# Transformer layer with differential attention, mLSTM, feed-forward, prompt and sample tokens

A Trainium2 kernel in Tile, and a series of changes to it. Each change is traced through the code, then its result is given.

The kernel keeps the activations in `self.X`, 128 partitions by eight chunks by 544 tokens, and streams weights through the `raw` and `wt` pools. In `mix`, `run(project(...))` projects one half of a head's q, k or v at a time and calls `side.step()` after each half; a step resumes the active generators of the queues `prep`, `attn`, `ml`, `mls` and `smp`, and a queue's width bounds how many are active. `attn_block` forms scores on TensorE into `aux` PSUM tiles, applies bias and softmax on VectorE and ScalarE through `L` tiles, transposes, and multiplies by `vt`. `ml_head` and `ml_sample_head` use the same small pools, with sample states in `cs` tiles and masked values in `vb`. Order comes from the traced accesses of each tile and from the slots of each tag.

## The kernel

This version passes the check below. Parts that the changes do not touch are left out, as marked.

~~~python
import math
from contextlib import ExitStack
import numpy as np
import concourse.bass as bass
import concourse.tile as tile
from concourse import mybir
from concourse.bass import IndirectOffsetOnAxis
F32 = mybir.dt.float32
F32R = mybir.dt.float32r
I32 = mybir.dt.int32
AF = mybir.ActivationFunctionType
ALU = mybir.AluOpType
AX = mybir.AxisListType
PSUM = bass.MemoryType.PSUM
D = 1024
SEQ = 512
NB = 8
NT = 4
NS = NB * NT
T = SEQ + NS
HA = 288
HB = T - HA
BLOCKS = (((0, 128), (128, 128), (256, 32)), ((288, 128), (416, 128)))
PAST = 512
PAGE = 128
NPG = PAST // PAGE
H = 4
DH = 128
DQ = 64
FFN = 2816
KT = D // 128
KF = FFN // 128
LATE = 10
WK = 4
A_STEPS = 5
KEPT = 3
TAIL = 3
SETUP = "t00 t01 t02 t03 t04 h00 h01 a00 h02 a01 t05 h03 a02 t06 t07 w00 m04 h04 w04 w10 d03 h05 a05 m14 h06 w14 d04 a06 h07 a07 t10 t11 m04 t12 m14 w20 w24 h10 d10 m21 t13 h11 d11 m21 t14 h12 d12 m21 t15 h13 d13 m21 t16 h14 d14 m21 t17 h15 d15 m21 h16 d16 m21 h17 d17 m21 s01"
MLX = 1
NQ = 2
GSTEP = 2
AHEAD = 3
NBK = 32
MAXD = 128
EPS = 1e-6
NEG = -1.0e30
LAM0 = 0.8 - 0.6 * math.exp(-0.3 * 0)
def _bucket(n):
    n = np.maximum(n, 0)
    me = NBK // 2
    ratio = np.maximum(n, me).astype(np.float32) / np.float32(me)
    large = me + (np.log(ratio).astype(np.float32) / np.float32(math.log(MAXD / me))
                  * np.float32(NBK - me)).astype(np.int32)
    return np.where(n < me, n, np.minimum(large, NBK - 1))
class _Pack:
    def __init__(self):
        self.cols = {}
        self.parts = []
        self.w = 0
    def add(self, name, a):
        a = np.asarray(a, np.float32)
        self.cols[name] = (self.w, a.shape[0], a.shape[1])
        self.parts.append((self.w, a))
        self.w += a.shape[1]
    def array(self):
        out = np.zeros((128, self.w), np.float32)
        for o, a in self.parts:
            out[:a.shape[0], o:o + a.shape[1]] = a
        return out
def _constants():
    P = np.arange(128)
# ... lines 72 to 99 left out
    su.add("rstm", np.tile(s[None, :] % NT != 0, (H, 1)))
    su.add("rsta", np.tile(np.where(s[None, :] % NT == 0, NEG, 0.0), (H, 1)))
# ... lines 102 to 109 left out
class _Side:
    def __init__(self):
        self.queues = {}
        self.active = {}
        self.width = {}
    def queue(self, name, width):
        self.queues[name] = []
        self.active[name] = []
        self.width[name] = width
    def add(self, name, gen):
        self.queues[name].append(gen)
# ... lines 121 to 128 left out
    def drain_queue(self, name):
        while self.queues[name] or self.active[name]:
            self.step()
    def drain(self):
        while any(self.queues.values()) or any(self.active.values()):
            self.step()
def _take(gen, n):
    for _ in range(n):
        next(gen)
def _run(*gens):
    while gens:
        gens = [g for g in gens if next(g, StopIteration) is not StopIteration]
class _Builder:
    def __init__(self, tc, ins, outs, ctx):
        self.tc = tc
        self.nc = tc.nc
        self.i = ins
        self.o = outs
        self.ctx = ctx
        self.cb, self.cm, self.cs = _constants()
    def cols(self, half):
        return slice(0, HA) if half == 0 else slice(HA, T)
    def hw(self, half):
        return HA if half == 0 else HB
    def load_raw(self, src, cols):
        nk = src.shape[1]
        t = self.raw.tile([128, 8, 256], F32, name="raw")
        self.nc.sync.dma_start(out=t[:, 0:nk, 0:cols], in_=src)
        return t
# ... lines 158 to 168 left out
    def w_tiles(self, pool=None):
        return [(pool or self.wt).tile([128, WK, 128], F32R, name=name) for name in ("wh", "wl")]
# ... lines 171 to 179 left out
    def mmh(self, ps, w, hs, half):
        hh, hl = hs[half][:2]
        return self.mm3(ps, w, lambda k: hh[:, k, :], lambda k: hl[:, k, :], 0, True, KT)
    def acc_tile(self, half):
        return self.acc.tile([128, 512], F32, name="acc")[:, 0:self.hw(half)]
    def smp_tile(self, half):
        return self.smp.tile([128, 512], F32, name="smp")[:, 0:self.hw(half)]
    def ps_tile(self):
        return self.aux.tile([128, 512], F32, name="aux")
    def table(self):
        self.tc.keep_in_program_order(self.nc.scalar.preload_act_table_set("natural_log_exp_and_others"))
    def rstd_act(self, src, dim, out):
        nc = self.nc
        n = out.shape[0]
        nc.scalar.activation(out=out, in_=src, func=AF.Ln, scale=1.0 / dim, bias=self.eps[0:n, 0:1])
        nc.scalar.activation(out=out, in_=out, func=AF.Exp, scale=-0.5)
    def rstd(self, ss, n, out):
        ps = self.ps_tile()
        self.nc.tensor.matmul(ps[:, 0:n], lhsT=self.ones, rhs=ss, start=True, stop=True)
        self.rstd_act(ps[:, 0:n], D, out)
    def h_tiles(self, half):
        n = self.hw(half)
        return [self.h8.tile([128, KT, HA], F32R, name="h8")[:, :, 0:n] for _ in range(2)]
    def h_high(self, half, k, gi, hh, xk=None):
        xk = self.X[:, k, self.cols(half)] if xk is None else xk
        self.nc.scalar.activation(out=hh[:, k, :], in_=xk, func=AF.Copy, scale=self.gain[:, gi * KT + k:gi * KT + k + 1])
    def h_low(self, half, k, gi, hh, hl, xk=None):
        xk = self.X[:, k, self.cols(half)] if xk is None else xk
        self.nc.vector.scalar_tensor_tensor(out=hl[:, k, :], in0=xk, scalar=self.gain[:, gi * KT + k:gi * KT + k + 1],
                                            in1=hh[:, k, :].bitcast(F32), op0=ALU.mult, op1=ALU.subtract)
    def h_sums(self, hs, half):
        nc = self.nc
        n = self.hw(half)
        ss = self.tmp.tile([128, HA], F32, name="ssp%d" % half, bufs=1)[:, 0:n]
        for k in range(KT):
            sq = ss if k == 0 else self.tmp.tile([128, HA], F32, name="sq", bufs=3)[:, 0:n]
# ... lines 216 to 220 left out
    def rs(self, hs, half):
        hh, hl, ss, r = hs[half]
        if r is None:
            r = self.rp.tile([128, HA], F32, name="r%d" % half)[:, 0:self.hw(half)]
            self.rstd(ss, self.hw(half), r)
            hs[half] = (hh, hl, ss, r)
        return r
    def post_tiles(self, pool, name):
        self.yt = [pool.tile([128, KT, HA], F32, name=name)[:, :, 0:self.hw(half)] for half in range(2)]
        self.ssp = [self.tmp.tile([128, HA], F32, name="ssp%d" % half, bufs=1)[:, 0:self.hw(half)] for half in range(2)]
    def post_evac(self, ps, m, half, gi, first, hold=False):
# ... lines 232 to 234 left out
        sq = ss if first else self.tmp.tile([128, HA], F32, name="sqe")[:, 0:self.hw(half)]
# ... lines 236 to 240 left out
    def bridge_rstd(self, half):
        r = self.tmp.tile([128, HA], F32, name="rpost", bufs=1)[:, 0:self.hw(half)]
        self.rstd(self.ssp[half], self.hw(half), r)
        return r
# ... lines 245 to 265 left out
    def ffn_views(self, li):
        return [self.i[n][0, li].rearrange("(k p) m -> p k m", p=128)
                for n in ("ffn_w_gate", "ffn_w_up", "ffn_w_down")]
    def ffn_first(self, li, between=None):
        raws = [self.raw.tile([128, 8, 256], F32, name="raw") for _ in range(2)]
# ... lines 271 to 291 left out
    def u_tiles(self, li, ctx):
        up = ctx.enter_context(self.tc.tile_pool(name="u%d" % li, bufs=1))
        fp = ctx.enter_context(self.tc.tile_pool(name="ft%d" % li, bufs=2))
        return up.tile([128, KF, T], F32R, name="uh%d" % li), self.u_rows(up, li, 0, KF - LATE), fp
    def u_rows(self, pool, li, m0, m1):
        t = pool.tile([128, m1 - m0, T], F32R, name="ul%d_%d" % (li, m0))
        return [t[:, m, :] for m in range(m1 - m0)]
    def ffn(self, li, hs, ws, gpost, finish, before=None, u=None, lead=None, done=None):
# ... lines 300 to 302 left out
        def weight():
            return ready.pop(0) if ready else next(gen)
        with ExitStack() as ctx:
            uh, ul, fp = u or self.u_tiles(li, ctx)
            sgs = {}
            def gate_out(pg, m, half, early=False):
                n = self.hw(half)
                sg = fp.tile([128, HA], F32, name="sg", bufs=3)[:, 0:n]
                nc.vector.tensor_tensor(out=sg, in0=pg, in1=self.rs(hs, half), op=ALU.mult)
                if early:
                    t = self.tmp.tile([128, HA], F32, name="sqe")[:, 0:n]
# ... lines 314 to 320 left out
            def upper_out(pu, m, half):
                sl = self.cols(half)
                sg = sgs.pop((m, half))
                uu = fp.tile([128, HA], F32, name="uu", bufs=1)[:, 0:self.hw(half)]
# ... lines 325 to 328 left out
            def gate(m, half, w):
                pg = self.acc_tile(half)
                _run(self.mmh(pg, w, hs, half))
                gate_out(pg, m, half)
            def upper(m, half, w):
                pu = self.acc_tile(half)
                _run(self.mmh(pu, w, hs, half))
                upper_out(pu, m, half)
# ... lines 337 to 366 left out
            ul.extend(self.u_rows(ctx.enter_context(self.tc.tile_pool(name="ul%d" % li, bufs=1)), li, KF - LATE, KF))
# ... lines 368 to 375 left out
            def tiles(m):
                cs = slice(m * 128, m * 128 + 128)
                ra = self.raw.tile([128, 16, 128], F32, name="raw")
                nc.sync.dma_start(out=ra, in_=wd[:, 0:16, cs])
                rb = self.raw.tile([128, 16, 128], F32, name="raw")
                nc.sync.dma_start(out=rb[:, 0:6, :], in_=wd[:, 16:22, cs])
                for k0, nk in groups:
                    yield k0, self.split(ra[:, k0:] if k0 < 16 else rb[:, k0 - 16:], nk, 0)
            def product(m, halves, ws, hold=False):
                ps = [self.acc_tile(half) for half in halves]
                for k0, w in ws:
# ... lines 387 to 420 left out
    def memory(self):
        nc, tc, ec = self.nc, self.tc, self.ctx.enter_context
        self.per = ec(tc.tile_pool(name="per", bufs=1))
        self.h8 = ec(tc.tile_pool(name="h8", bufs=4))
        self.raw = ec(tc.tile_pool(name="raw", bufs=2))
        self.wt = ec(tc.tile_pool(name="wt", bufs=24 // WK))
        self.tmp = ec(tc.tile_pool(name="tmp", bufs=2))
        self.rp = ec(tc.tile_pool(name="rp", bufs=1))
        self.acc = ec(tc.tile_pool(name="accp", bufs=3, space=PSUM))
        self.aux = ec(tc.tile_pool(name="auxp", bufs=3, space=PSUM))
        self.smp = ec(tc.tile_pool(name="smpp", bufs=2, space=PSUM))
        per = self.per
        self.X = per.tile([128, KT, T], F32, name="X")
        self.base = per.tile([128, self.cb.w], F32, name="base")
        self.ident = self.base[:, 0:128]
        self.gain = per.tile([128, 48], F32, name="gain")
        self.ones = per.tile([128, 128], F32, name="ones")
        nc.vector.memset(self.ones, 1.0)
        self.eps = per.tile([128, 1], F32, name="eps")
        nc.vector.memset(self.eps, EPS)
    def setup(self):
# ... lines 442 to 447 left out
        early = self.tc.tile_pool(name="early", bufs=1)
        pool = early.__enter__()
        xt = pool.tile([128, 5, D], F32, name="xt")
        gt = pool.tile([48, 128], F32, name="gt")
# ... lines 452 to 457 left out
        def second():
            for b, (t0, n) in enumerate(BLOCKS[1]):
                n0 = min(t0 + n, SEQ) - t0
                nc.sync.dma_start(out=xt[0:n0, 3 + b, :], in_=xp[t0:t0 + n0, :])
            nc.sync.dma_start(out=xt[n0:n0 + NS, 4, :], in_=xs)
# ... lines 463 to 478 left out
        def parts(half, k):
            hh, hl = hs[half][:2]
            self.h_high(half, k, 0, hh, xps[half, k])
            self.h_low(half, k, 0, hh, hl, xps[half, k])
        def copy(half, k, f):
            f(out=self.X[:, k, self.cols(half)], in_=xps.pop((half, k)))
        def sums(*halves):
            _run(*(self.h_sums(hs, half) for half in halves))
# ... lines 487 to 489 left out
        def split(a, k0):
            w[a].extend(self.split(first[a % 2][:, k0:], WK, a // 2 * 128))
        def step(a, n):
            _take(products[a], n)
# ... lines 494 to 518 left out
    def mix_consts(self, mp, gk):
        nc = self.nc
        i = self.i
        self.mc = mp.tile([128, self.cm.w], F32, name="mixc")
        nc.sync.dma_start(out=self.mc, in_=i["c_mix"])
        w = self.cs.cols["oh"][0]
        sc = gk.tile([128, w], F32, name="setupc")
        nc.sync.dma_start(out=sc, in_=i["c_setup"][:, 0:w])
        lq = gk.tile([2, 2, DQ], F32, name="lq")
        nc.gpsimd.dma_start(out=lq[:, 0, :], in_=i["lam_q"][0])
        nc.gpsimd.dma_start(out=lq[:, 1, :], in_=i["lam_k"][0])
        self.hg = mp.tile([128, 2], F32, name="hg")
        nc.gpsimd.dma_start(out=self.hg[:, 0:1], in_=i["attn_norm"].rearrange("o d -> d o"))
        nc.gpsimd.dma_start(out=self.hg[:, 1:2], in_=i["mlstm_norm"].rearrange("o d -> d o"))
        pt = gk.tile([128, NB * NPG], I32, name="pt")
# ... lines 534 to 536 left out
        def mcv(name):
            o, r, w = self.cm.cols[name]
            return self.mc[0:r, o:o + w]
        def scv(name):
            o, r, w = self.cs.cols[name]
            return sc[0:r, o:o + w]
        self.mcv, self.scv = mcv, scv
        rows = gk.tile([128, 2], I32, name="rows")
        nc.vector.tensor_copy(out=rows, in_=scv("rows"))
        self.strip = mp.tile([128, H, 256], F32, name="strip")
# ... lines 547 to 549 left out
        self.sbias = mp.tile([128, 256], F32, name="sbias")
# ... lines 551 to 553 left out
        lp = gk.tile([2, DQ], F32, name="lp")
        le = gk.tile([2, 1], F32, name="le")
# ... lines 556 to 561 left out
        self.nlam = mp.tile([128, 1], F32, name="nlam")
        nc.vector.tensor_scalar(out=self.nlam, in0=ps[:, 0:1], scalar1=-1.0, scalar2=-LAM0, op0=ALU.mult, op1=ALU.add)
        self.lamsel = mp.tile([128, 1], F32, name="lamsel")
# ... lines 565 to 567 left out
        ptf = gk.tile([128, NB * NPG], F32, name="ptf")
        nc.vector.tensor_copy(out=ptf, in_=pt)
        nc.vector.tensor_scalar(out=ptf, in0=ptf, scalar1=float(PAGE), scalar2=mcv("pcol"), op0=ALU.mult, op1=ALU.add)
        self.idx = mp.tile([128, NB * NPG], I32, name="idx")
        nc.vector.tensor_copy(out=self.idx, in_=ptf)
    def bias_new(self, mp):
        self.sbnew = mp.tile([128, 2, NS], F32, name="sbnew")
# ... lines 575 to 579 left out
    def gate_weights(self):
        nc = self.nc
        win = self.i["w_in"][0].rearrange("(k p) m -> p k m", p=128)
        raw = self.rp.tile([128, 8, 8], F32, name="raw_gates")
        nc.sync.dma_start(out=raw, in_=win[:, :, 28 * 128:28 * 128 + 8])
        w = []
        for k0 in range(0, KT, WK):
            wh = self.wt.tile([128, WK, 128], F32R, name="wh")
# ... lines 588 to 605 left out
    def gates(self, mp, gk, ig, lf):
# ... lines 607 to 609 left out
        bg = gk.tile([H, 2], F32, name="bg")
        nc.gpsimd.dma_start(out=bg, in_=i["b_gates"][0].rearrange("a h -> h a"))
        m0 = gk.tile([H, NB], F32, name="m0")
# ... lines 613 to 615 left out
        e = gk.tile([H, T], F32, name="e")
# ... lines 617 to 621 left out
        m = gk.tile([H, T], F32, name="m")
# ... lines 623 to 625 left out
        S = slice(SEQ, T)
# ... lines 627 to 629 left out
        d0 = gk.tile([H, NS], F32, name="d0")
        d1 = gk.tile([H, NS], F32, name="d1")
# ... lines 632 to 634 left out
        t8 = gk.tile([H, NB], F32, name="t8")
# ... lines 636 to 639 left out
        ml = gk.tile([H, NB], F32, name="ml")
        nc.vector.tensor_copy(out=ml, in_=m[:, S].rearrange("h (b t) -> h b t", b=NB)[:, :, NT - 1])
        nc.gpsimd.dma_start(out=self.o["m_sample"][0].rearrange("b h -> h b"), in_=ml)
        row_r = gk.tile([H, T], F32, name="row_r")
        w = gk.tile([H, T], F32, name="row_w")
# ... lines 645 to 654 left out
        ce = gk.tile([36, T], F32, name="ce")
# ... lines 656 to 658 left out
        self.rw = mp.tile([36, 2, SEQ], F32R, name="rw")
# ... lines 660 to 664 left out
        self.sel36 = mp.tile([36, H, 128], F32R, name="sel36")
# ... lines 666 to 673 left out
        self.ccol = mp.tile([128, 4, H], F32, name="ccol")
        nc.vector.tensor_copy(out=self.ccol, in_=pv[:, :, 0:H])
        self.ecol = mp.tile([128, 4, H], F32, name="ecol")
        nc.vector.tensor_copy(out=self.ecol, in_=pv[:, :, 32:32 + H])
        cs = gk.tile([NS, H], F32, name="ccols")
        nc.vector.tensor_copy(out=cs, in_=ps[0:NS, 144:144 + H])
        ex = gk.tile([H, 3, H, NS], F32, name="ex")
        dl = self.scv("delta").rearrange("a (h t) -> a h t", h=H)
        es = gk.tile([H, NS], F32, name="es")
# ... lines 683 to 689 left out
        self.sw = mp.tile([128, H, NS], F32, name="sw")
        nc.vector.tensor_copy(out=self.sw, in_=ps[:, 128:256].rearrange("p (h t) -> p h t", h=H))
        self.ecs = mp.tile([128, 1], F32, name="ecs")
        nc.vector.tensor_copy(out=self.ecs, in_=ps[:, 256:257])
        ds = mp.tile([NS, H, NS], F32, name="ds")
# ... lines 695 to 699 left out
        wl_ = gk.tile([NS, H, NS], F32, name="wlast")
        nc.vector.tensor_tensor(out=wl_, in0=ds, in1=self.scv("lastm").unsqueeze(1).to_broadcast([NS, H, NS]), op=ALU.mult)
        self.wss = mp.tile([NS, H], F32, name="wss")
        nc.vector.tensor_reduce(out=self.wss, in_=wl_, axis=AX.X, op=ALU.add)
        nst = gk.tile([NS, 128], F32, name="nst")
# ... lines 705 to 707 left out
        self.ncol = mp.tile([128, NS], F32, name="ncol")
        nc.vector.tensor_copy(out=self.ncol, in_=ps[:, 0:NS])
    def w_in_tile(self, mt):
        win = self.i["w_in"][0].rearrange("(k p) m -> p k m", p=128)
        return self.split(self.load_raw(win[:, :, mt * 128:mt * 128 + 128], 128), KT, 0)
    def proj_half(self, w, hs, dst, half, scale):
        ps = self.acc_tile(half)
        _run(self.mmh(ps, w, hs, half))
        self.proj_out(ps, hs, dst, half, scale)
# ... lines 717 to 723 left out
    def proj_to(self, w, hs, dst, scale):
        for half in range(2):
            self.proj_half(w, hs, dst, half, scale)
            yield
    def tok_major(self, src, dst):
        nc = self.nc
        ps = self.ps_tile()
        for b in range(4):
            nc.tensor.transpose(ps[:, b * 128:b * 128 + 128], src[:, b * 128:b * 128 + 128], self.ident)
        nc.scalar.copy(out=dst, in_=ps.rearrange("p (b d) -> p b d", b=4))
    def head_out(self, y, rows, which):
        nc = self.nc
        ps = self.ps_tile()
        nc.tensor.transpose(ps[:, 0:128], y, self.ident)
        nc.vector.tensor_scalar(out=rows, in0=ps[:, 0:128], scalar1=self.hg[:, which:which + 1], scalar2=None, op0=ALU.mult)
    def attn_head(self, h, k, v, side):
        nc = self.nc
        hd = self.hd
        kt = hd.tile([128, 4, 128], F32, name="kt")
        vt = hd.tile([128, 4, 132], F32, name="vt")
        for qb in range(4):
            side.add("attn", self.attn_block(h, qb, self.X[:, 4 + h, :], k, vt))
        self.tok_major(v, vt[:, :, 0:128])
        nc.gpsimd.dma_start(out=self.o["v_prompt"][0, 0].rearrange("(b p) h d -> p b h d", p=128)[:, :, h, :],
                            in_=vt[:, :, 0:128])
        yield
        self.tok_major(k, kt)
        nc.gpsimd.dma_start(out=self.o["k_prompt"][0, 0].rearrange("(b p) h d -> p b h d", p=128)[:, :, h, :], in_=kt)
        nc.vector.tensor_copy(out=self.kas[:, h, :], in_=k[:, SEQ:T])
        nc.vector.tensor_copy(out=self.vas[:, h, :], in_=v[:, SEQ:T])
        self.new_keys += 1
    def qz_diag(self, c, h):
        a = self.qz[c * 64:c * 64 + 64, 0, h, 4 * c:4 * c + 4]
        return bass.AP(tensor=a.tensor, offset=a.offset, ap=[a.ap[0], [4 * H * 32, 2], [H * 32 + 8, 4], [1, NT]])
    def comp(self, c):
        return slice(c * 64, c * 64 + 64), slice(64 - c * 64, 128 - c * 64)
    def key_parts(self, k):
        nc = self.nc
        self.ks = [self.pg.tile([128, 528], F32R, name="cs", bufs=2)[:, 0:SEQ] for _ in range(2)]
        for c, kc in enumerate(self.ks):
            own, other = self.comp(c)
            nc.scalar.copy(out=kc[own], in_=k[own, 0:SEQ])
            nc.vector.tensor_tensor(out=kc[other], in0=k[own, 0:SEQ], in1=kc[own].bitcast(F32), op=ALU.subtract)
    def query_parts(self, q):
        nc = self.nc
        self.qt = qt = self.pg.tile([128, 4, 128], F32R, name="vb", bufs=1)
        for c in range(2):
            own, other = self.comp(c)
            for rows in (own, other):
                nc.scalar.copy(out=qt[rows, c, :], in_=q[own])
            nc.vector.tensor_tensor(out=qt[own, 2, :], in0=q[own], in1=qt[own, c, :].bitcast(F32), op=ALU.subtract)
    def attn_block(self, h, qb, q, k, vt):
        nc = self.nc
        wk = self.wk
        n = (qb + 1) * 128
        P = []
        z = wk.tile([128, 6], F32, name="z", bufs=6)
        for c in range(2):
            ps = self.ps_tile()
            own, other = self.comp(c)
            if qb == 0:
                nc.tensor.matmul(ps[:, 0:n], lhsT=q[own, 0:128], rhs=k[own, 0:n], start=True, stop=True)
            else:
                nc.tensor.matmul(ps[:, 0:n], lhsT=self.qt[:, c, :], rhs=self.ks[c][:, 0:n], start=True, stop=False)
                nc.tensor.matmul(ps[:, 0:n], lhsT=self.qt[own, 2, :], rhs=self.ks[c][own, 0:n], start=False, stop=True)
            L = wk.tile([128, 512], F32, name="L", bufs=5)
            f = max(n - 256, 0)
            strip = self.strip[:, h, :]
            if f:
                nc.vector.tensor_tensor_reduce(L[:, 0:f], ps[:, 0:f], strip[:, 0:1].to_broadcast([128, f]), 1.0, -3.0e38,
                                               ALU.add, ALU.max, z[:, 4 + c:5 + c])
            nc.vector.tensor_tensor_reduce(L[:, f:n], ps[:, f:n], strip[:, 256 - n + f:256], 1.0,
                                           z[:, 4 + c:5 + c] if f else -3.0e38, ALU.add, ALU.max, z[:, c:c + 1])
            nc.vector.tensor_scalar_mul(z[:, c:c + 1], z[:, c:c + 1], -1.0)
            nc.scalar.activation(out=L[:, 0:n], in_=L[:, 0:n], func=AF.Exp, bias=z[:, c:c + 1],
                                 accum_out=z[:, 2 + c:3 + c])
            P.append(L)
        self.blocks_left -= 1
        if qb == 0:
            self.key_parts(k)
        if qb < 3:
            self.query_parts(q[:, n:n + 128])
        nc.vector.reciprocal(out=z[:, 2:4], in_=z[:, 2:4])
        nc.vector.tensor_tensor(out=z[:, 3:4], in0=z[:, 3:4], in1=self.nlam, op=ALU.mult)
        nc.vector.tensor_scalar(out=P[1][:, 0:n], in0=P[1][:, 0:n], scalar1=z[:, 3:4], scalar2=None, op0=ALU.mult)
        nc.vector.scalar_tensor_tensor(out=P[0][:, 0:n], in0=P[0][:, 0:n], scalar=z[:, 2:3], in1=P[1][:, 0:n],
                                       op0=ALU.mult, op1=ALU.add)
        yield
        yield
        ps = self.ps_tile()
        for kb in range(qb + 1):
            nc.tensor.transpose(ps[:, kb * 128:kb * 128 + 128], P[0][:, kb * 128:kb * 128 + 128], self.ident)
        aT = wk.tile([128, 512], F32, name="aT", bufs=2)
        nc.scalar.copy(out=aT[:, 0:n], in_=ps[:, 0:n])
        yield
        po = self.ps_tile()
        for kb in range(qb + 1):
            nc.tensor.matmul(po[:, 0:128], lhsT=aT[:, kb * 128:kb * 128 + 128], rhs=vt[:, kb, 0:128],
                             start=kb == 0, stop=kb == qb)
        y = wk.tile([128, 128], F32, name="y", bufs=3)
        nc.scalar.activation(out=y, in_=po[:, 0:128], func=AF.Square, accum_out=z[:, 4:5])
        self.rstd_act(z[:, 4:5], DH, z[:, 4:5])
        nc.vector.tensor_scalar(out=y, in0=po[:, 0:128], scalar1=z[:, 4:5], scalar2=None, op0=ALU.mult)
        yield
        self.head_out(y, self.X[:, h, qb * 128:qb * 128 + 128], 0)
    def attn_samples(self):
        nc = self.nc
        wk = self.wk
        caches = [self.i[n][0].rearrange("n p h d -> (n p) (h d)") for n in ("cache_k", "cache_v")]
        def page(which, b, pg):
            t = self.pg.tile([128, 512], F32, name="pgin", bufs=7)
            nc.gpsimd.indirect_dma_start(out=t[:, 0:512], out_offset=None, in_=caches[which],
                                         in_offset=IndirectOffsetOnAxis(ap=self.idx[:, b * NPG + pg:b * NPG + pg + 1], axis=0))
            return t[:, 0:512]
        vtok = self.mp.tile([NS, H, 128], F32, name="vas_tok")
# ... lines 839 to 841 left out
        for g in range(2):
            lg = self.smp.tile([128, 512], F32, name="smp")
            last = None
            def scores(p, j, kT):
                for h in range(H):
                    nc.tensor.matmul(lg[32 * h:32 * h + 32, p * 256:p * 256 + 256], lhsT=self.qz[:, 4 * g + j, h, :],
                                     rhs=kT[:, h, :], start=j == 0, stop=j == 3, tile_position=(0, 32 * h))
            for p in range(NPG // 2):
                for j in range(4):
                    kT = self.pg.tile([128, H, 256], F32, name="pgT", bufs=2)
                    for e in range(2):
# ... lines 853 to 856 left out
                        ps = self.smp.tile([128, 512], F32, name="smp")
# ... lines 858 to 867 left out
            if g == 0:
                while self.new_keys < H:
                    yield
                for src, dst, name in ((self.vas, vtok, "v_sample"), (self.kas, None, "k_sample")):
                    ps = self.smp.tile([128, 512], F32, name="smp")
                    for h in range(H):
                        nc.tensor.transpose(ps[0:NS, h * 128:h * 128 + 128], src[:, h, :], self.ident)
                    if dst is None:
                        dst = self.pg.tile([128, H, 256], F32, name="pgT", bufs=2)[0:NS, :, 0:128]
# ... lines 877 to 879 left out
            Ls = self.pg.tile([128, PAST + NS], F32, name="Ls", bufs=1)
            z = wk.tile([128, 6], F32, name="z", bufs=6)
# ... lines 882 to 885 left out
            ln = self.smp.tile([128, 512], F32, name="smp")
# ... lines 887 to 896 left out
            s2 = self.pg.tile([128, 128], F32, name="s2", bufs=1)
            nc.vector.tensor_scalar(out=s2, in0=self.mcv("sel2"), scalar1=z[:, 2:3], scalar2=None, op0=ALU.mult)
            yield
            ps = self.smp.tile([128, 512], F32, name="smp")
# ... lines 901 to 903 left out
            aT = self.pg.tile([128, 512], F32, name="saT", bufs=1)
            nc.scalar.copy(out=aT, in_=ps)
            ps2 = self.smp.tile([128, 512], F32, name="smp")
            nc.tensor.matmul(ps2[0:NS, 0:128], lhsT=Ls[:, PAST:PAST + NS], rhs=s2, start=True, stop=True)
            an = self.pg.tile([NS, 128], F32, name="san", bufs=1)
            nc.scalar.copy(out=an, in_=ps2[0:NS, 0:128])
            yield
            po = self.smp.tile([128, 512], F32, name="smp")
# ... lines 912 to 923 left out
            y = wk.tile([128, 128], F32, name="y", bufs=3)
# ... lines 925 to 928 left out
            y2 = wk.tile([128, 128], F32, name="y", bufs=3)
# ... lines 930 to 933 left out
            ps = self.smp.tile([128, 512], F32, name="smp")
            nc.tensor.transpose(ps[:, 0:128], y, self.ident)
            src = ps[:, 0:128].rearrange("p (j x) -> p j x", j=4)[:, :, 0:16].rearrange("p j (h t) -> p h j t", h=H)
            dst = self.X[:, 0:H, SEQ + 16 * g:SEQ + 16 * g + 16].rearrange("p h (j t) -> p h j t", j=4)
            nc.vector.tensor_scalar(out=dst, in0=src, scalar1=self.hg[:, 0:1], scalar2=None, op0=ALU.mult)
            yield
    def ml_norm(self, num, den, e, n, z):
# ... lines 941 to 944 left out
        y = self.wk.tile([128, 128], F32, name="y", bufs=3)
# ... lines 946 to 949 left out
    def ml_head(self, h, q, k, v):
        nc = self.nc
        hd, wk = self.hd, self.wk
        kt = hd.tile([128, 4, 128], F32, name="kt")
        vt = hd.tile([128, 4, 132], F32, name="vt")
        nc.vector.memset(vt[:, :, 128:130], 1.0)
        br = self.ps_tile()
        nc.tensor.matmul(br, lhsT=self.sel36[:, h, :], rhs=self.rw[:, 0, :], start=True, stop=True)
        E = wk.tile([128, 512], F32, name="L", bufs=5).rearrange("p (c t) -> p c t", c=4)
        nc.vector.tensor_tensor(out=E, in0=br.rearrange("p (c t) -> p c t", c=4),
# ... lines 960 to 964 left out
        bw = self.ps_tile()
        nc.tensor.matmul(bw, lhsT=self.sel36[:, h, :], rhs=self.rw[:, 1, :], start=True, stop=True)
        qw = wk.tile([128, 512], F32, name="L", bufs=5)
        nc.vector.tensor_tensor(out=qw[:, 128:512], in0=q[:, 128:512], in1=bw[:, 128:512], op=ALU.mult)
        fw = wk.tile([128, 4], F32, name="fw")
        nc.vector.tensor_copy(out=fw, in_=bw.rearrange("p (c t) -> p c t", c=4)[:, :, 127])
        self.tok_major(v, vt[:, :, 0:128])
        yield
        ps = self.ps_tile()
        for c in range(4):
            s = slice(c * 128, c * 128 + 128)
            nc.tensor.matmul(ps[:, s], lhsT=k[:, s], rhs=q[:, s], start=True, stop=True)
        for c in range(4):
            nc.vector.tensor_scalar(out=kt[:, c, :], in0=kt[:, c, :], scalar1=E[:, c, 127:128], scalar2=None, op0=ALU.mult)
# ... lines 979 to 981 left out
        C = None
        last = None
        for c in range(4):
            s = slice(c * 128, c * 128 + 128)
            kv = self.ps_tile()
            nc.tensor.matmul(kv[:, 0:130], lhsT=kt[:, c, :], rhs=vt[:, c, 0:130], start=True, stop=True)
            Cn = wk.tile([128, 132], F32, name="C")
            if c == 0:
                nc.vector.tensor_copy(out=Cn[:, 0:130], in_=kv[:, 0:130])
            else:
                nc.vector.scalar_tensor_tensor(out=Cn[:, 0:130], in0=C[:, 0:130], scalar=fw[:, c:c + 1], in1=kv[:, 0:130],
                                               op0=ALU.mult, op1=ALU.add)
            num = self.ps_tile()
            nc.tensor.matmul(num[:, 0:130], lhsT=pt[:, c, :], rhs=vt[:, c, 0:130], start=True, stop=c == 0)
            if c:
                nc.tensor.matmul(num[:, 0:130], lhsT=qw[:, s], rhs=C[:, 0:130], start=False, stop=True)
            z = wk.tile([128, 6], F32, name="z", bufs=6)
            y = self.ml_norm(num[:, 0:128], num[:, 128:129], self.ecol[:, c, h:h + 1], 128, z)
# ... lines 1000 to 1002 left out
            C = Cn
# ... lines 1004 to 1007 left out
        if h == H - 1:
            ps = self.ps_tile()
            nc.tensor.transpose(ps[0:H, 0:128], self.nnew[:, NS:NS + H], self.ident)
            nst = wk.tile([128, 128], F32, name="y", bufs=3)[0:H, :]
            nc.vector.tensor_copy(out=nst, in_=ps[0:H, 0:128])
            nc.gpsimd.dma_start(out=self.o["n_prompt"][0, 0], in_=nst)
    def ml_state(self):
        nc = self.nc
        sC = self.i["state_C"][0]
        for h in range(H):
            for q2 in range(2):
                C = self.pg.tile([128, 4, 132], F32, name="cs", bufs=2)
                nc.gpsimd.dma_start(out=C[:, :, 0:128], in_=sC[4 * q2:4 * q2 + 4, h].rearrange("b d e -> d b e"))
                nc.gpsimd.tensor_copy(out=C[:, :, 128:130],
                                      in_=self.ncol[:, 16 * q2:16 * q2 + 16].rearrange("p (b h) -> p b h", h=H)[:, :, h:h + 1].to_broadcast([128, 4, 2]))
                yield C
    def ml_sample_head(self, h):
        nc = self.nc
        wk = self.wk
        maskb = self.mcv("maskb")
        oC = self.o["C_sample"][0]
        while self.blocks_left:
            yield
        ahead = [next(self.states), next(self.states)]
        ps = self.ps_tile()
        for a in range(2):
            nc.tensor.transpose(ps[0:NS, a * 128:a * 128 + 128], self.sm[:, 1 + a, h, :], self.ident)
        nc.tensor.matmul(ps[0:NS, 256:256 + NS], lhsT=self.sm[:, 1, h, :], rhs=self.sm[:, 0, h, :], start=True, stop=True)
        ks = wk.tile([NS, 128], F32, name="ks", bufs=1)
        nc.vector.tensor_scalar(out=ks, in0=ps[0:NS, 0:128], scalar1=self.wss[:, h:h + 1], scalar2=None, op0=ALU.mult)
        vs = wk.tile([NS, 132], F32, name="vs", bufs=1)
        nc.vector.memset(vs[:, 128:130], 1.0)
        nc.vector.tensor_copy(out=vs[:, 0:128], in_=ps[0:NS, 128:256])
        b0, b1, b2 = (slice(a * NS, a * NS + NS) for a in range(3))
        kr = wk.tile([3 * NS, 128], F32R, name="kr", bufs=1)
        for b in (b0, b2):
            nc.scalar.copy(out=kr[b], in_=ks)
        nc.vector.tensor_tensor(out=kr[b1], in0=ks, in1=kr[b0].bitcast(F32), op=ALU.subtract)
        vr = wk.tile([3 * NS, 128], F32R, name="vr", bufs=1)
        for b in (b0, b1):
            nc.scalar.copy(out=vr[b], in_=vs[:, 0:128])
        nc.vector.tensor_tensor(out=vr[b2], in0=vs[:, 0:128], in1=vr[b0].bitcast(F32), op=ALU.subtract)
        p = wk.tile([NS, NS], F32, name="ps")
        nc.vector.tensor_tensor(out=p, in0=ps[0:NS, 256:256 + NS], in1=self.ds[:, h, :], op=ALU.mult)
# ... lines 1052 to 1056 left out
        ns = self.ps_tile()
        nc.tensor.matmul(ns[0:NS, 0:130], lhsT=p, rhs=vs[:, 0:130], start=True, stop=False)
        for q2 in range(2):
            C = ahead[q2]
            for bb in range(4):
                b = 4 * q2 + bb
                nc.tensor.matmul(ns[0:NS, 0:130], lhsT=self.qwm[:, b, :], rhs=C[:, bb, 0:130], start=False, stop=b == NB - 1)
        nc.scalar.copy(out=self.nsb[32 * h:32 * h + 32, 0:130], in_=ns[0:NS, 0:130])
        yield
        for q2 in range(2):
            C = ahead[q2]
            vb = self.pg.tile([128, 4, 128], F32R, name="vb", bufs=1)[0:3 * NS]
            nc.vector.tensor_tensor(out=vb, in0=vr.bitcast(F32).unsqueeze(1).to_broadcast([3 * NS, 4, 128]),
                                    in1=maskb[:, 4 * q2:4 * q2 + 4].unsqueeze(2).to_broadcast([3 * NS, 4, 128]), op=ALU.mult)
            yield
            kv = self.ps_tile()
            nc.tensor.matmul(kv, lhsT=kr, rhs=vb, start=True, stop=True)
            for bb in range(4):
                b = 4 * q2 + bb
# ... lines 1076 to 1078 left out
        ps = self.ps_tile()
        nc.tensor.matmul(ps[:, 0:NB], lhsT=ks, rhs=maskb[0:NS], start=True, stop=True)
        n3 = self.nnew[:, 0:NS].rearrange("p (b h) -> p b h", h=H)[:, :, h]
        nc.vector.tensor_tensor(out=n3, in0=self.ncol[:, 0:NS].rearrange("p (b h) -> p b h", h=H)[:, :, h], in1=w[:, :, NT - 1], op=ALU.mult)
        nc.vector.tensor_tensor(out=n3, in0=n3, in1=ps[:, 0:NB], op=ALU.add)
        yield
    def ml_sample_end(self):
        nc = self.nc
        z = self.wk.tile([128, 6], F32, name="z", bufs=6)
# ... lines 1088 to 1090 left out
        nc.tensor.transpose(ps[:, 0:128], y, self.ident)
        nc.vector.tensor_scalar(out=self.X[:, H:2 * H, SEQ:T], in0=ps[:, 0:128].rearrange("p (h t) -> p h t", h=H),
                                scalar1=self.hg[:, 1:2], scalar2=None, op0=ALU.mult)
        nc.tensor.transpose(ps[0:NS, 128:256], self.nnew[:, 0:NS], self.ident)
        nst = self.wk.tile([128, 128], F32, name="y", bufs=3)[0:NS, :]
# ... lines 1096 to 1115 left out
    def mix(self, hs, ws, gpost, finish, before):
        nc, tc = self.nc, self.tc
        gen, ready = ws
        def weight():
            return ready.pop(0) if ready else next(gen)
        xd = tc.dram_tile([128, KT, T], F32, name="x_keep")
        def keep(half):
            nc.gpsimd.dma_start(out=xd[:, :, self.cols(half)], in_=self.X[:, :, self.cols(half)])
        keep(0)
        side = _Side()
        side.queue("prep", 1)
        side.queue("attn", 4)
        side.queue("ml", 1)
        side.queue("mls", 1)
        side.queue("smp", 1)
        with ExitStack() as ctx:
            ec = ctx.enter_context
            mp = self.mp = ec(tc.tile_pool(name="mixp", bufs=1))
            hdp = tc.tile_pool(name="hd", bufs=2, side="right")
            self.hd = hdp.__enter__()
            gkp = tc.tile_pool(name="gk", bufs=1)
            def project(*jobs):
                for dst, scale in jobs:
                    yield from self.proj_to(weight(), hs, dst, scale)
            def tile_of(name):
                return self.hd.tile([128, T], F32, name=name)
            def run(g, steps=1, marks=()):
                for _ in g:
                    with ExitStack() as after:
                        for ins in marks:
                            after.enter_context(tc.issue_after(ins))
                        for _ in range(steps):
                            side.step()
            aq = [self.X[:, 4 + h, :] for h in range(H)]
            asc, msc = DQ ** -0.5, DH ** -0.5
            with gkp as gk:
                side.add("prep", self.mix_consts(mp, gk))
                side.step()
                ig = gk.tile([H, T], F32, name="ig")
                lf = gk.tile([H, T], F32, name="lf")
                k, v = tile_of("k"), tile_of("v")
                w = [weight() for _ in range(3)]
                def gate_rows(ps, half):
                    r, sl = self.rs(hs, half), self.cols(half)
                    low = self.tmp.tile([128, HA], F32, name="sqe")[0:36, 0:self.hw(half)]
                    nc.scalar.copy(out=low, in_=ps[64:100])
                    nc.vector.tensor_tensor(out=low, in0=ps[0:36], in1=low, op=ALU.add)
                    nc.vector.tensor_tensor(out=ig[:, sl], in0=low[0:4], in1=r[0:4, :], op=ALU.mult)
                    nc.vector.tensor_tensor(out=lf[:, sl], in0=low[32:36], in1=r[32:36, :], op=ALU.mult)
                for half in range(2):
                    ps = [self.acc_tile(half)]
                    if half:
                        ps += [self.acc_tile(half), self.ps_tile()[:, 0:HB]]
                    else:
                        ps += [self.smp_tile(half), self.smp_tile(half)]
                    products = [f(p, x, hs, half) for f, p, x in zip((self.mm_gates, self.mmh, self.mmh), ps, w)]
                    if half:
                        _run(*products)
                    else:
                        _run(products[0])
                        next(before)
# ... lines 1177 to 1180 left out
                    for p, dst, scale in ((ps[1], aq[0], asc), (ps[2], k, None)):
                        mark = self.proj_out(p, hs, dst, half, scale)
                side.add("prep", self.gates(mp, gk, ig, lf))
                side.add("prep", self.bias_new(mp))
                run(project((v, None), *((aq[h], asc) for h in range(1, 1 + NQ))), GSTEP, (self.last_mm, mark.ins))
                side.drain()
            self.wk = ec(tc.tile_pool(name="wk", bufs=2))
            self.pg = ec(tc.tile_pool(name="pg", bufs=2))
            self.qz = mp.tile([128, NB, H, 32], F32, name="qz")
            nc.gpsimd.memset(self.qz, 0.0)
            self.kas = mp.tile([128, H, NS], F32, name="kas")
            self.vas = mp.tile([128, H, NS], F32, name="vas")
            self.sm = mp.tile([128, 3, H, NS], F32, name="sm")
            self.qwm = mp.tile([128, NB, NS], F32, name="qwm")
            nc.gpsimd.memset(self.qwm, 0.0)
            self.nsb = mp.tile([128, 132], F32, name="nsb")
            self.nnew = mp.tile([128, NS + H], F32, name="nnew")
            self.states = self.ml_state()
            self.new_keys = 0
            self.blocks_left = 4 * H
            side.add("prep", self.attn_head(0, k, v, side))
            run(project(*((aq[h], asc) for h in range(1 + NQ, H))))
            for h in range(H):
                for c in range(2):
                    nc.gpsimd.tensor_copy(
                        out=self.qz_diag(c, h),
                        in_=aq[h][c * 64:c * 64 + 64, SEQ:T].rearrange("p (g j t) -> p g j t", g=2, j=4))
            side.add("smp", self.attn_samples())
            for h in range(1, H):
                k, v = tile_of("k"), tile_of("v")
                run(project((k, None), (v, None)))
                side.add("prep", self.attn_head(h, k, v, side))
            for h in range(H):
                qkv = [tile_of(n) for n in "qkv"]
                run(project(*zip(qkv, (None, msc, None))))
                side.add("ml", self.ml_head(h, *qkv))
                for a, src in enumerate(qkv):
                    nc.vector.tensor_copy(out=self.sm[:, a, h, :], in_=src[:, SEQ:T])
                side.add("mls", self.ml_sample_head(h))
            side.add("mls", self.ml_sample_end())
            og = []
            ogs = mp.tile([128, H, NS], F32, name="ogs")
            for h in range(H):
                w = weight()
                og.append(tile_of("qkvq"[h]))
                for half in range(2):
                    self.out_gate(w, hs, half, og[h])
                    side.step()
                    for _ in range(MLX):
                        side.step("ml")
                nc.gpsimd.tensor_copy(out=ogs[:, h, :], in_=og[h][:, SEQ:T])
            for q in ("ml", "prep", "attn"):
                side.drain_queue(q)
            def gated(c0, c1):
                for h in range(H):
                    y = self.X[:, H + h, c0:c1]
                    nc.vector.tensor_tensor(out=y, in0=y, in1=og[h][:, c0:c1], op=ALU.mult)
# ... lines 1238 to 1240 left out
            yp = tc.tile_pool(name="y8", bufs=2, side="right")
# ... lines 1242 to 1251 left out
            def tiles(last, pool):
                for m in range(last):
                    if m % 2 == 0:
                        raw = self.load_raw(wo[:, :, m * 128:m * 128 + 256], 256)
                    yield m, self.split(raw, KT, m % 2 * 128, pool)
            gen = tiles(KT, None)
            ws = [next(gen) for _ in range(KEPT)]
            def mat(i, m, w, half):
                if i == 3:
                    nc.scalar.dma_start(out=self.X[:, :, self.cols(half)], in_=xd[:, :, self.cols(half)])
                ps = self.acc_tile(half)
                _run(self.mmh(ps, w, ms, half))
                self.post_evac(ps, m, half, gpost, i == 0)
# ... lines 1265 to 1275 left out
        with tc.tile_pool(name="wt2", bufs=(KT - KEPT) * KT // WK) as pool:
# ... lines 1277 to 1282 left out
        def rest():
            next(finish)
            yp.__exit__(None, None, None)
            yield
        return rest()
    def final(self):
# ... lines 1289 to 1291 left out
        xt = [self.h8.tile([128, 2, D], F32, name="h8") for _ in range(2)]
        xs = self.per.tile([NS, D], F32, name="xs_tok")
        blocks = [[(t0, n, x) for (t0, n), x in zip(BLOCKS[half], (xt[half][:, 0, :], xt[half][:, 1, :], xs))]
                  for half in range(2)]
        def plain(t0, n, x, kk):
            ps = self.ps_tile()
            for k in range(4):
                nc.tensor.transpose(ps[0:n, k * 128:k * 128 + 128], self.X[:, kk * 4 + k, t0:t0 + n], self.ident)
            nc.scalar.copy(out=x[:, kk * 512:kk * 512 + 512], in_=ps[0:n, :])
        def before():
            for t0, n, x in blocks[1]:
                for kk in range(2):
                    plain(t0, n, x, kk)
        late = KT - TAIL
        tps = {}
        def turn(half, i, kk, ks):
            t0, n, _ = blocks[half][i]
            c0 = t0 - half * HA
            if (half, i, kk) not in tps:
                tps[half, i, kk] = self.ps_tile() if half and i else self.smp.tile([128, 512], F32, name="smp")
# ... lines 1312 to 1324 left out
        def sums(half, i, ss, out, start, stop):
            t0, n, _ = blocks[half][i]
            c0 = t0 - half * HA
            nc.tensor.matmul(out, lhsT=ss[:, c0:c0 + n], rhs=self.ones[:, 0:1], start=start, stop=stop)
# ... lines 1329 to 1343 left out
        ps = self.acc.tile([128, 512], F32, name="acc")
        rt = self.tmp.tile([128, 3], F32, name="rt")
# ... lines 1346 to 1367 left out
_INS = ['x_prompt', 'x_sample', 'cache_k', 'cache_v', 'state_C', 'state_n', 'state_m', 'page_table', 'rel_bias',
        'norm_gains', 'ffn_w_gate', 'ffn_w_up', 'ffn_w_down', 'w_in', 'b_gates', 'lam_q', 'lam_k', 'attn_norm',
        'mlstm_norm', 'w_out']
_OUTS = [('y_prompt', (1, SEQ, D)), ('y_sample', (NB, NT, D)),
# ... lines 1372 to 1375 left out
def kernel(**inputs):
# ... lines 1377 to 1383 left out
    for name, a in data.items():
        arrays[f"in_{name}_dram"] = a
        ins[name] = nc.dram_tensor(f"in_{name}_dram", a.shape, mybir.dt.from_np(a.dtype), kind="ExternalInput").ap()
    for i, (name, shape) in enumerate(_OUTS):
        outs[name] = nc.dram_tensor(f"out_{i}_dram", shape, F32, kind="ExternalOutput").ap()
# ... lines 1389 to 1394 left out
~~~

## The check

Each version is built for the chip and then run in the instruction-level simulator with its race detector on. The run must end, and the outputs must be finite and agree with the reference within bounds. A version can fail by a data race (a PSUM bank conflict among them), a semaphore race, a deadlock, NaN or inf, wrong values, a read of memory that it has not written, or a refusal by the build. The simulator fills memory that was never written with NaN and refuses most reads of bytes that still belong to an earlier tile. Tile gives a tile its slot at its first write; tiles of one tag take their slots in the order in which the code first writes them, while other ready work may be reordered; a deadlock over slots is found when the kernel is built.

## Change 1, to the kernel above

~~~diff
--- before.py
+++ after.py
@@ -742,7 +742,7 @@
         kt = hd.tile([128, 4, 128], F32, name="kt")
         vt = hd.tile([128, 4, 132], F32, name="vt")
         for qb in range(4):
-            side.add("attn", self.attn_block(h, qb, self.X[:, 4 + h, :], k, vt))
+            side.add("attn", self.attn_block(h, qb, self.X[:, 4 + h, qb * 128:qb * 128 + 128], k, vt))
         self.tok_major(v, vt[:, :, 0:128])
         nc.gpsimd.dma_start(out=self.o["v_prompt"][0, 0].rearrange("(b p) h d -> p b h d", p=128)[:, :, h, :],
                             in_=vt[:, :, 0:128])
@@ -757,36 +757,35 @@
         return bass.AP(tensor=a.tensor, offset=a.offset, ap=[a.ap[0], [4 * H * 32, 2], [H * 32 + 8, 4], [1, NT]])
     def comp(self, c):
         return slice(c * 64, c * 64 + 64), slice(64 - c * 64, 128 - c * 64)
-    def key_parts(self, k):
-        nc = self.nc
-        self.ks = [self.pg.tile([128, 528], F32R, name="cs", bufs=2)[:, 0:SEQ] for _ in range(2)]
-        for c, kc in enumerate(self.ks):
-            own, other = self.comp(c)
-            nc.scalar.copy(out=kc[own], in_=k[own, 0:SEQ])
-            nc.vector.tensor_tensor(out=kc[other], in0=k[own, 0:SEQ], in1=kc[own].bitcast(F32), op=ALU.subtract)
-    def query_parts(self, q):
-        nc = self.nc
-        self.qt = qt = self.pg.tile([128, 4, 128], F32R, name="vb", bufs=1)
-        for c in range(2):
-            own, other = self.comp(c)
-            for rows in (own, other):
-                nc.scalar.copy(out=qt[rows, c, :], in_=q[own])
-            nc.vector.tensor_tensor(out=qt[own, 2, :], in0=q[own], in1=qt[own, c, :].bitcast(F32), op=ALU.subtract)
     def attn_block(self, h, qb, q, k, vt):
         nc = self.nc
         wk = self.wk
         n = (qb + 1) * 128
         P = []
+        if qb == 1:
+            self.ks = ks = [self.pg.tile([128, 4, 132], F32R, name="cs", bufs=2).rearrange("p a b -> p (a b)")[:, 0:SEQ] for _ in range(2)]
+            for c, kc in enumerate(ks):
+                own, other = self.comp(c)
+                nc.scalar.copy(out=kc[own], in_=k[own, 0:SEQ])
+                nc.vector.tensor_tensor(out=kc[other], in0=k[own, 0:SEQ], in1=kc[own].bitcast(F32), op=ALU.subtract)
+        if qb:
+            ks = self.ks
+            qt = self.pg.tile([128, 4, 128], F32R, name="vb", bufs=2)
+            for c in range(2):
+                own, other = self.comp(c)
+                for rows in (own, other):
+                    nc.scalar.copy(out=qt[rows, c, :], in_=q[own])
+                nc.vector.tensor_tensor(out=qt[own, 2, :], in0=q[own], in1=qt[own, c, :].bitcast(F32), op=ALU.subtract)
         z = wk.tile([128, 6], F32, name="z", bufs=6)
         for c in range(2):
             ps = self.ps_tile()
             own, other = self.comp(c)
             if qb == 0:
-                nc.tensor.matmul(ps[:, 0:n], lhsT=q[own, 0:128], rhs=k[own, 0:n], start=True, stop=True)
+                nc.tensor.matmul(ps[:, 0:n], lhsT=q[own], rhs=k[own, 0:n], start=True, stop=True)
             else:
-                nc.tensor.matmul(ps[:, 0:n], lhsT=self.qt[:, c, :], rhs=self.ks[c][:, 0:n], start=True, stop=False)
-                nc.tensor.matmul(ps[:, 0:n], lhsT=self.qt[own, 2, :], rhs=self.ks[c][own, 0:n], start=False, stop=True)
-            L = wk.tile([128, 512], F32, name="L", bufs=5)
+                nc.tensor.matmul(ps[:, 0:n], lhsT=qt[:, c, :], rhs=ks[c][:, 0:n], start=True, stop=False)
+                nc.tensor.matmul(ps[:, 0:n], lhsT=qt[own, 2, :], rhs=ks[c][own, 0:n], start=False, stop=True)
+            L = wk.tile([128, 512], F32, name="L", bufs=4)
             f = max(n - 256, 0)
             strip = self.strip[:, h, :]
             if f:
@@ -798,11 +797,6 @@
             nc.scalar.activation(out=L[:, 0:n], in_=L[:, 0:n], func=AF.Exp, bias=z[:, c:c + 1],
                                  accum_out=z[:, 2 + c:3 + c])
             P.append(L)
-        self.blocks_left -= 1
-        if qb == 0:
-            self.key_parts(k)
-        if qb < 3:
-            self.query_parts(q[:, n:n + 128])
         nc.vector.reciprocal(out=z[:, 2:4], in_=z[:, 2:4])
         nc.vector.tensor_tensor(out=z[:, 3:4], in0=z[:, 3:4], in1=self.nlam, op=ALU.mult)
         nc.vector.tensor_scalar(out=P[1][:, 0:n], in0=P[1][:, 0:n], scalar1=z[:, 3:4], scalar2=None, op0=ALU.mult)
@@ -955,7 +949,7 @@
         nc.vector.memset(vt[:, :, 128:130], 1.0)
         br = self.ps_tile()
         nc.tensor.matmul(br, lhsT=self.sel36[:, h, :], rhs=self.rw[:, 0, :], start=True, stop=True)
-        E = wk.tile([128, 512], F32, name="L", bufs=5).rearrange("p (c t) -> p c t", c=4)
+        E = wk.tile([128, 512], F32, name="L", bufs=4).rearrange("p (c t) -> p c t", c=4)
         nc.vector.tensor_tensor(out=E, in0=br.rearrange("p (c t) -> p c t", c=4),
                                 in1=self.mcv("tri").unsqueeze(1).to_broadcast([128, 4, 128]), op=ALU.add)
         for c in range(4):
@@ -964,7 +958,7 @@
         yield
         bw = self.ps_tile()
         nc.tensor.matmul(bw, lhsT=self.sel36[:, h, :], rhs=self.rw[:, 1, :], start=True, stop=True)
-        qw = wk.tile([128, 512], F32, name="L", bufs=5)
+        qw = wk.tile([128, 512], F32, name="L", bufs=4)
         nc.vector.tensor_tensor(out=qw[:, 128:512], in0=q[:, 128:512], in1=bw[:, 128:512], op=ALU.mult)
         fw = wk.tile([128, 4], F32, name="fw")
         nc.vector.tensor_copy(out=fw, in_=bw.rearrange("p (c t) -> p c t", c=4)[:, :, 127])
@@ -1026,8 +1020,6 @@
         wk = self.wk
         maskb = self.mcv("maskb")
         oC = self.o["C_sample"][0]
-        while self.blocks_left:
-            yield
         ahead = [next(self.states), next(self.states)]
         ps = self.ps_tile()
         for a in range(2):
@@ -1065,7 +1057,7 @@
         yield
         for q2 in range(2):
             C = ahead[q2]
-            vb = self.pg.tile([128, 4, 128], F32R, name="vb", bufs=1)[0:3 * NS]
+            vb = self.pg.tile([128, 4, 128], F32R, name="vb", bufs=2)[0:3 * NS]
             nc.vector.tensor_tensor(out=vb, in0=vr.bitcast(F32).unsqueeze(1).to_broadcast([3 * NS, 4, 128]),
                                     in1=maskb[:, 4 * q2:4 * q2 + 4].unsqueeze(2).to_broadcast([3 * NS, 4, 128]), op=ALU.mult)
             yield
~~~

The change moves the `ks` and `qt` splits into the blocks that use them, gives `vb` two slots and `L` four, and removes the `blocks_left` wait and decrement. Two things are to be checked: whether the two `cs` slots pass between `self.ks` and the `self.states` tiles without a cyclic wait, and whether four `L` slots serve the interleaved `attn_block` and `ml_head` tiles.

`run` traces 2 steps for head 3's queries, 4 for the keys and values of each of heads 1 to 3, and 6 for the first mLSTM head: 20 before `ml_sample_head(0)` is added. A block has four yields, so five resumes. With width 4 a head's blocks start together, in steps 1, 7, 12 and 17, and all reads of `ks` and `qt` lie in the first resume. Each `cs` pair is read by blocks 1 to 3 before the next head's block 1 writes. Head 3's last read is in step 17; `next(self.states)` first runs in step 21. No `cs` or `vb` slot waits for later code.

Each block writes two `L` tiles; `P[1]` ends in the first resume, `P[0]` at the transposes of the third. Blocks 0 to 2 keep three and block 3 takes the fourth, so its second waits for block 0's transposes. Meanwhile its score `ps` holds one of three `aux` slots; the transposes take another and need only `P[0]`. Attention last reads `L` in step 19, and `ml_head(0)` writes `E` in step 21.

Verdict: it passes the check.

Result: the version passed the check.

## Change 2, on top of change 1

~~~diff
--- before.py
+++ after.py
@@ -1116,7 +1116,7 @@
         keep(0)
         side = _Side()
         side.queue("prep", 1)
-        side.queue("attn", 4)
+        side.queue("attn", 3)
         side.queue("ml", 1)
         side.queue("mls", 1)
         side.queue("smp", 1)
@@ -1189,7 +1189,6 @@
             self.nnew = mp.tile([128, NS + H], F32, name="nnew")
             self.states = self.ml_state()
             self.new_keys = 0
-            self.blocks_left = 4 * H
             side.add("prep", self.attn_head(0, k, v, side))
             run(project(*((aq[h], asc) for h in range(1 + NQ, H))))
             for h in range(H):
~~~

The change sets the width of the `attn` queue to 3 instead of 4 and deletes the initialisation of `blocks_left`. Two things are to be checked: whether every `cs`, `vt` and `L` tile gets its slot in the traced order of three attention blocks beside `ml_head` and `ml_sample_head`, and whether no code that still runs uses `self.blocks_left`.

Twenty steps precede `ml_sample_head(0)`, and a block takes five resumes. Three places give 60 resumes, but in step 6 only head 0's block 3 is active, since `attn_head(1)` first runs in step 7: 58 are used, while the twelve blocks of heads 0 to 2 need 60. In step 21 two of them still hold places, so only block 0 of head 3 starts; it writes no `cs`. In that step `ahead = [next(self.states), next(self.states)]` takes `cs` 2 of 2.

In step 22 block 1 needs a `cs` pair for `ks` and waits. Blocks 1 and 2 write their `qt` from `q` alone: `vb` 2 of 2, freed only by matmuls that read `ks`. The sample head's `vb` then waits, and its `C = ahead[q2]` tiles stay held behind that `vb` and `kv`. `cs` waits for `vb`, and `vb` waits for `cs`. With `E` the three blocks fill the four `L` slots, so block 2's second would wait for block 0's transposes, which read only `P[0]`; head 2's `vt` is last read in step 20. Neither starts this.

`self.blocks_left` has no remaining reader or decrement; deleting its initialisation breaks nothing. The build meets the slot circle.

Verdict: it deadlocks.

Result: the version deadlocked.

~~~text
DeadlockException: Deadlock detected!
Tile vs_7480 (needed by I-7481, InstMemset from kernel.py::1031) is waiting for a slot of tag 'vs' (without tag= or offset=, a tile's tag is its name) of pool 'wk' (bufs=1); all of that tag's slots are held by vs_6955.
Tile h8_9035 (needed by I-9037, InstTensorCopy from kernel.py::1240) is waiting for a slot of tag 'h8' (without tag= or offset=, a tile's tag is its name) of pool 'h8' (bufs=4); all of that tag's slots are held by h8_4514, h8_4515, h8_4821, h8_4822.
Tile cs_6995 (needed by I-6997, InstTensorCopy from kernel.py::769) is waiting for a slot of tag 'cs' (without tag= or offset=, a tile's tag is its name) of pool 'pg' (bufs=2); all of that tag's slots are held by cs_6943, cs_6946.
[cut]
~~~

## Change 3, on top of change 1

~~~diff
--- before.py
+++ after.py
@@ -770,7 +770,7 @@
                 nc.vector.tensor_tensor(out=kc[other], in0=k[own, 0:SEQ], in1=kc[own].bitcast(F32), op=ALU.subtract)
         if qb:
             ks = self.ks
-            qt = self.pg.tile([128, 4, 128], F32R, name="vb", bufs=2)
+            qt = self.pg.tile([128, 4, 128], F32R, name="vb", bufs=1)
             for c in range(2):
                 own, other = self.comp(c)
                 for rows in (own, other):
@@ -785,7 +785,7 @@
             else:
                 nc.tensor.matmul(ps[:, 0:n], lhsT=qt[:, c, :], rhs=ks[c][:, 0:n], start=True, stop=False)
                 nc.tensor.matmul(ps[:, 0:n], lhsT=qt[own, 2, :], rhs=ks[c][own, 0:n], start=False, stop=True)
-            L = wk.tile([128, 512], F32, name="L", bufs=4)
+            L = wk.tile([128, 512], F32, name="L", bufs=5)
             f = max(n - 256, 0)
             strip = self.strip[:, h, :]
             if f:
@@ -797,6 +797,7 @@
             nc.scalar.activation(out=L[:, 0:n], in_=L[:, 0:n], func=AF.Exp, bias=z[:, c:c + 1],
                                  accum_out=z[:, 2 + c:3 + c])
             P.append(L)
+        self.blocks_left -= 1
         nc.vector.reciprocal(out=z[:, 2:4], in_=z[:, 2:4])
         nc.vector.tensor_tensor(out=z[:, 3:4], in0=z[:, 3:4], in1=self.nlam, op=ALU.mult)
         nc.vector.tensor_scalar(out=P[1][:, 0:n], in0=P[1][:, 0:n], scalar1=z[:, 3:4], scalar2=None, op0=ALU.mult)
@@ -949,7 +950,7 @@
         nc.vector.memset(vt[:, :, 128:130], 1.0)
         br = self.ps_tile()
         nc.tensor.matmul(br, lhsT=self.sel36[:, h, :], rhs=self.rw[:, 0, :], start=True, stop=True)
-        E = wk.tile([128, 512], F32, name="L", bufs=4).rearrange("p (c t) -> p c t", c=4)
+        E = wk.tile([128, 512], F32, name="L", bufs=5).rearrange("p (c t) -> p c t", c=4)
         nc.vector.tensor_tensor(out=E, in0=br.rearrange("p (c t) -> p c t", c=4),
                                 in1=self.mcv("tri").unsqueeze(1).to_broadcast([128, 4, 128]), op=ALU.add)
         for c in range(4):
@@ -958,7 +959,7 @@
         yield
         bw = self.ps_tile()
         nc.tensor.matmul(bw, lhsT=self.sel36[:, h, :], rhs=self.rw[:, 1, :], start=True, stop=True)
-        qw = wk.tile([128, 512], F32, name="L", bufs=4)
+        qw = wk.tile([128, 512], F32, name="L", bufs=5)
         nc.vector.tensor_tensor(out=qw[:, 128:512], in0=q[:, 128:512], in1=bw[:, 128:512], op=ALU.mult)
         fw = wk.tile([128, 4], F32, name="fw")
         nc.vector.tensor_copy(out=fw, in_=bw.rearrange("p (c t) -> p c t", c=4)[:, :, 127])
@@ -1020,6 +1021,8 @@
         wk = self.wk
         maskb = self.mcv("maskb")
         oC = self.o["C_sample"][0]
+        while self.blocks_left:
+            yield
         ahead = [next(self.states), next(self.states)]
         ps = self.ps_tile()
         for a in range(2):
@@ -1057,7 +1060,7 @@
         yield
         for q2 in range(2):
             C = ahead[q2]
-            vb = self.pg.tile([128, 4, 128], F32R, name="vb", bufs=2)[0:3 * NS]
+            vb = self.pg.tile([128, 4, 128], F32R, name="vb", bufs=1)[0:3 * NS]
             nc.vector.tensor_tensor(out=vb, in0=vr.bitcast(F32).unsqueeze(1).to_broadcast([3 * NS, 4, 128]),
                                     in1=maskb[:, 4 * q2:4 * q2 + 4].unsqueeze(2).to_broadcast([3 * NS, 4, 128]), op=ALU.mult)
             yield
@@ -1116,7 +1119,7 @@
         keep(0)
         side = _Side()
         side.queue("prep", 1)
-        side.queue("attn", 4)
+        side.queue("attn", 2)
         side.queue("ml", 1)
         side.queue("mls", 1)
         side.queue("smp", 1)
~~~

The change returns `vb` to one slot and `L` to five, restores the `blocks_left` decrement and wait, and sets the `attn` width to 2. Two things are to be checked: whether the two `vt` slots in `hd` can be recycled in traced order with two blocks active, and whether all attention uses of `cs` and `vb` are traced before `ml_sample_head` passes its wait.

`hd` has two `vt` slots, first written in the order heads 0, 1, 2, 3, then `ml_head(0)`. Twenty steps are traced before `ml_head(0)` is added; two places give 40 resumes, exactly the eight blocks of heads 0 and 1. Head 2's blocks 0 and 1 run in steps 21 to 25, and blocks 2 and 3 start in step 26. `ml_head(0)` starts in step 21, while heads 2 and 3 hold `vt` 2 of 2, so its memset of `vt` waits for the `po` matmuls of head 2's block 3.

Before step 26 `ml_head(0)` also traces `kv`, an `aux` tile whose first write has `rhs=vt[:, c, 0:130]`. Block 2's score `ps` is a later `aux` tile, so it may not be written before `kv`. Thus `po` waits for block 2's and 3's scores, these for `kv`, `kv` for `vt`, and `vt` for `po`. Block 2's `qt` keeps the only `vb` slot, and block 3's waits behind it.

`blocks_left` starts at 16 and falls once per block after its score matmuls, so every attention use of `cs` and `vb` is traced before the wait ends. The build stops on the `vt` circle.

Verdict: it deadlocks.

Result: the version deadlocked.

~~~text
DeadlockException: Deadlock detected!
Tile vs_8521 (needed by I-8522, InstMemset from kernel.py::1034) is waiting for a slot of tag 'vs' (without tag= or offset=, a tile's tag is its name) of pool 'wk' (bufs=1); all of that tag's slots are held by vs_7980.
Tile h8_8901 (needed by I-8903, InstTensorCopy from kernel.py::1244) is waiting for a slot of tag 'h8' (without tag= or offset=, a tile's tag is its name) of pool 'h8' (bufs=4); all of that tag's slots are held by h8_4514, h8_4515, h8_4821, h8_4822.
Tile cs_7466 (needed by I-7468, InstTensorCopy from kernel.py::769) is waiting for a slot of tag 'cs' (without tag= or offset=, a tile's tag is its name) of pool 'pg' (bufs=2); all of that tag's slots are held by cs_6753, cs_6754.
[cut]
~~~

## Change 4, on top of change 1

~~~diff
--- before.py
+++ after.py
@@ -770,12 +770,13 @@
                 nc.vector.tensor_tensor(out=kc[other], in0=k[own, 0:SEQ], in1=kc[own].bitcast(F32), op=ALU.subtract)
         if qb:
             ks = self.ks
-            qt = self.pg.tile([128, 4, 128], F32R, name="vb", bufs=2)
+            qt = self.pg.tile([128, 4, 128], F32R, name="vb", bufs=1)
             for c in range(2):
                 own, other = self.comp(c)
                 for rows in (own, other):
                     nc.scalar.copy(out=qt[rows, c, :], in_=q[own])
                 nc.vector.tensor_tensor(out=qt[own, 2, :], in0=q[own], in1=qt[own, c, :].bitcast(F32), op=ALU.subtract)
+        if qb == 1: yield
         z = wk.tile([128, 6], F32, name="z", bufs=6)
         for c in range(2):
             ps = self.ps_tile()
@@ -785,7 +786,7 @@
             else:
                 nc.tensor.matmul(ps[:, 0:n], lhsT=qt[:, c, :], rhs=ks[c][:, 0:n], start=True, stop=False)
                 nc.tensor.matmul(ps[:, 0:n], lhsT=qt[own, 2, :], rhs=ks[c][own, 0:n], start=False, stop=True)
-            L = wk.tile([128, 512], F32, name="L", bufs=4)
+            L = wk.tile([128, 512], F32, name="L", bufs=5)
             f = max(n - 256, 0)
             strip = self.strip[:, h, :]
             if f:
@@ -797,6 +798,7 @@
             nc.scalar.activation(out=L[:, 0:n], in_=L[:, 0:n], func=AF.Exp, bias=z[:, c:c + 1],
                                  accum_out=z[:, 2 + c:3 + c])
             P.append(L)
+        self.blocks_left -= 1
         nc.vector.reciprocal(out=z[:, 2:4], in_=z[:, 2:4])
         nc.vector.tensor_tensor(out=z[:, 3:4], in0=z[:, 3:4], in1=self.nlam, op=ALU.mult)
         nc.vector.tensor_scalar(out=P[1][:, 0:n], in0=P[1][:, 0:n], scalar1=z[:, 3:4], scalar2=None, op0=ALU.mult)
@@ -949,7 +951,7 @@
         nc.vector.memset(vt[:, :, 128:130], 1.0)
         br = self.ps_tile()
         nc.tensor.matmul(br, lhsT=self.sel36[:, h, :], rhs=self.rw[:, 0, :], start=True, stop=True)
-        E = wk.tile([128, 512], F32, name="L", bufs=4).rearrange("p (c t) -> p c t", c=4)
+        E = wk.tile([128, 512], F32, name="L", bufs=5).rearrange("p (c t) -> p c t", c=4)
         nc.vector.tensor_tensor(out=E, in0=br.rearrange("p (c t) -> p c t", c=4),
                                 in1=self.mcv("tri").unsqueeze(1).to_broadcast([128, 4, 128]), op=ALU.add)
         for c in range(4):
@@ -958,7 +960,7 @@
         yield
         bw = self.ps_tile()
         nc.tensor.matmul(bw, lhsT=self.sel36[:, h, :], rhs=self.rw[:, 1, :], start=True, stop=True)
-        qw = wk.tile([128, 512], F32, name="L", bufs=4)
+        qw = wk.tile([128, 512], F32, name="L", bufs=5)
         nc.vector.tensor_tensor(out=qw[:, 128:512], in0=q[:, 128:512], in1=bw[:, 128:512], op=ALU.mult)
         fw = wk.tile([128, 4], F32, name="fw")
         nc.vector.tensor_copy(out=fw, in_=bw.rearrange("p (c t) -> p c t", c=4)[:, :, 127])
@@ -1020,6 +1022,8 @@
         wk = self.wk
         maskb = self.mcv("maskb")
         oC = self.o["C_sample"][0]
+        while self.blocks_left:
+            yield
         ahead = [next(self.states), next(self.states)]
         ps = self.ps_tile()
         for a in range(2):
@@ -1057,7 +1061,7 @@
         yield
         for q2 in range(2):
             C = ahead[q2]
-            vb = self.pg.tile([128, 4, 128], F32R, name="vb", bufs=2)[0:3 * NS]
+            vb = self.pg.tile([128, 4, 128], F32R, name="vb", bufs=1)[0:3 * NS]
             nc.vector.tensor_tensor(out=vb, in0=vr.bitcast(F32).unsqueeze(1).to_broadcast([3 * NS, 4, 128]),
                                     in1=maskb[:, 4 * q2:4 * q2 + 4].unsqueeze(2).to_broadcast([3 * NS, 4, 128]), op=ALU.mult)
             yield
@@ -1116,7 +1120,7 @@
         keep(0)
         side = _Side()
         side.queue("prep", 1)
-        side.queue("attn", 4)
+        side.queue("attn", 3)
         side.queue("ml", 1)
         side.queue("mls", 1)
         side.queue("smp", 1)
~~~

The change adds a `yield` after the splits in block `qb == 1`, returns `vb` to one slot and `L` to five, restores the `blocks_left` wait, and sets the `attn` width to 3. Two things are to be checked: whether that block's matmuls can release `qt` before a later block's `vb` and `aux` tiles depend on it, and whether `vt` slots recycle in traced order.

In the first step `attn_head(0)` queues four blocks, and width 3 makes blocks 0, 1 and 2 active, resumed in that order. Block 1 writes its `cs` pair and its `qt`, the single `vb` slot, then stops at `if qb == 1: yield`, before its score matmuls. Block 2 has no such yield: in the same step it traces its own `qt` and its two score tiles `ps`. Block 1's score tiles are traced only at its second resume.

So in `aux` order block 2's `ps` comes before block 1's. Block 2's first score matmul reads its `qt`, which waits for `vb` 1 of 1, held by block 1's `qt`. That slot is freed by block 1's matmuls, and these write `aux` tiles that may not be written before block 2's. `vb` waits for `aux` order, and `aux` order waits for `vb`; free `aux` slots do not help.

The two `vt` slots go to heads 0 and 1, and the first reuse is in `attn_head(2)`, needing `po` from all of head 0's blocks. That lies behind the closed circle, and the `blocks_left` wait only delays the tracing of `ml_sample_head`. The deadlock stands in head 0.

Verdict: it deadlocks.

Result: the version deadlocked.

~~~text
DeadlockException: Deadlock detected!
Tile vs_7855 (needed by I-7856, InstMemset from kernel.py::1035) is waiting for a slot of tag 'vs' (without tag= or offset=, a tile's tag is its name) of pool 'wk' (bufs=1); all of that tag's slots are held by vs_7421.
Tile vb_5405 (needed by I-5406, InstTensorCopy from kernel.py::777) is waiting for a slot of tag 'vb' (without tag= or offset=, a tile's tag is its name) of pool 'pg' (bufs=1); all of that tag's slots are held by vb_5398.
Tile cs_5871 (needed by I-5873, InstTensorCopy from kernel.py::769) is waiting for a slot of tag 'cs' (without tag= or offset=, a tile's tag is its name) of pool 'pg' (bufs=2); all of that tag's slots are held by cs_5392, cs_5393.
[cut]
~~~
